# A change to a kernel

A Trainium2 kernel in raw Bass. Each change is traced through the code before it is run; then its result is given, and at the end why.

## The inputs

From the reference program:

~~~python
D_MODEL = 1024
BATCH = 1
SEQ = 512
DEPTH = 1
CHUNK = 64
Q_BLOCK = 128
A_HEADS = 8
A_HEAD_DIM = 64
A_WIDTH = A_HEADS * A_HEAD_DIM
B_HEADS = 8
B_Q_RANK = 256
B_KV_RANK = 128
B_NOPE = 64
B_ROPE = 32
B_V_DIM = 64
B_WIDTH = B_HEADS * B_V_DIM
ROPE_BASE = 10000.0
FFN_HIDDEN = 2816
NORM_EPS = 1e-6
NEG_INF = -1e30
IN_SIZES = (A_WIDTH, A_WIDTH, A_WIDTH, A_HEADS, B_Q_RANK, B_KV_RANK, B_ROPE, D_MODEL, D_MODEL)
IN_WIDTH = 3 * A_WIDTH + A_HEADS + B_Q_RANK + B_KV_RANK + B_ROPE + 2 * D_MODEL
NSA_HEADS = 16
NSA_KV_GROUPS = 2
NSA_HEADS_PER_GROUP = NSA_HEADS // NSA_KV_GROUPS
NSA_HEAD_DIM = 64
CMP_BLOCK = 32
CMP_STRIDE = 16
CMP_HIDDEN = 256
SLC_BLOCK = 64
SLC_TOPN = 16
WINDOW = 512
ROPE_THETA = 500000.0
ROPE_DIM = NSA_HEAD_DIM // 4
FORCED_SCORE = 1.0e4
RET_HEADS = 8
RET_KEY_DIM = 64
RET_VAL_DIM = 128
RET_CHUNK = 128
RET_ROPE_THETA = 10000.0
D_FF = 2816
EPS = 1e-6
GN_EPS = 1e-5
NEG_INF_2 = -1e30
NSA_Q_W = NSA_HEADS * NSA_HEAD_DIM
D_IN = sum(IN_WIDTHS)
def setup_inputs(seed=0):
    out = dict(first_inputs(seed))
    for name, value in second_inputs(seed + 1).items():
        if name != "x":
            out[name + "_2"] = value
    return out
def setup_inputs(seed=0):
    import zlib
    import numpy as np
    out = dict(_drawn_inputs(seed))
    spreads = {}
    factors = {'q_a_norm_g': 8.0,
     'kv_a_norm_g': 6.924,
     'b_gate': 8.0,
     'ffn1_norm_2': 5.867,
     'mix_norm_2': 4.389,
     'cmp_pos_emb_2': 52.201,
     'ret_gn_gain_2': 23.613,
     'ffn2_norm_2': 20.52,
     'final_norm_2': 22.416}
    for name, (base, spread) in spreads.items():
        noise = np.random.default_rng([zlib.crc32(name.encode()), seed]).standard_normal(out[name].shape)
        drawn = base * np.exp(spread * noise) if base else spread * noise
        out[name] = __import__('jax').numpy.asarray(drawn.astype(out[name].dtype))
    for name, factor in factors.items():
        out[name] = (out[name] * factor).astype(out[name].dtype)
    return out
~~~

## The kernel

This version passes the check below. Parts that the changes do not touch are left out, as marked.

~~~python
from contextlib import ExitStack
import numpy as np
import concourse.bass as bass
from concourse import mybir
P = 128
D = 1024
S = 512
KT = D // P
TB = S // P
FF = 2816
FT = FF // P
RING = 4
# ... lines 13 to 17 left out
KOFF = [sum(S - P * j for j in range(b)) for b in range(TB + 1)]
# ... lines 19 to 30 left out
STAGES = [
    ("b1_qk", 8), ("b1_c", 3), ("b1_fk", 1), ("b1_v", 4),
    ("b1_ga", 8), ("b1_up", 4), ("b1_gb", 8), ("b1_merge", 8), ("b1_out", 8), ("f0_in", 2 * FT), ("f0_down", FT),
    ("f1_in", 2 * FT), ("f1_down", FT),
    ("b2_cmp", 2), ("b2_v", 2), ("b2_g", 1), ("b2_w1_q", 16), ("b2_k", 2), ("b2_nsa", 32),
    ("b2_gm", 8), ("b2_merge", 16), ("b2_out", 8), ("f2_in", 2 * FT), ("f2_down", FT),
# ... lines 37 to 43 left out
COLS = {}
# ... lines 45 to 52 left out
def build_program(nc, stream, xt, cols, tables, rows, decays, pos, w2, out):
    top = ExitStack()
    with top:
# ... lines 56 to 84 left out
        H = S // 2
        HT = KT // 2
        h = sb("h", [P, FT * S], F32, A0)
        scaled_x = sb("scaled_x", [P, KT, S], F32, A0 + 12 * K)
        t_raw = sb("t_raw", [P, 4, HT, H], F32, A0 + 28 * K)
        t_hi = sb("t_hi", [P, 4, HT, H], F32R, A0 + 44 * K)
        t_lo = sb("t_lo", [P, 4, HT, H], F32R, A0 + 60 * K)
        down_hi = sb("down_hi", [P, 4, S], F32R, A0 + 60 * K)
        down_lo = sb("down_lo", [P, 4, S], F32R, A0 + 68 * K)
        s_hi = sb("s_hi", [P, 4, HT * P], F32R, A0 + 76 * K)
        s_lo = sb("s_lo", [P, 4, HT * P], F32R, A0 + 84 * K)
        hid = sb("hid", [P, S], F32, A0 + 92 * K)
        snaps = sb("snaps", [P, 4, H], F32, A0 + 92 * K)
        s_raw = sb("s_raw", [P, 2, 2, HT * P], F32, N0)
        silu = [sb(f"silu{n}", [P, S], F32, at * K) for n, at in enumerate((90, 94))]
# ... lines 100 to 132 left out
        def mm3(to, a_hi, a_lo, b_hi, b_lo, start=True, stop=True):
# ... lines 134 to 136 left out
        def mm2(to, both, first, second, start=True, stop=True):
            nc.tensor.matmul(to, both, first, start=start, stop=False, skip_group_check=True)
            return nc.tensor.matmul(to, both, second, start=False, stop=stop, skip_group_check=True)
        def tile_chunk(slot, to, b_hi, b_lo, at=0, tiles=KT, normed=None):
# ... lines 141 to 147 left out
        norm_sems = {k: sem(f"norm_{k}") for k in ("squared", "summed", "root", "recip", "scaled", "hi", "lo", "low", "added")}
        norms = dict.fromkeys(norm_sems, 0)
        def count_up(**added):
            before = dict(norms)
            for k, n in added.items():
# ... lines 153 to 179 left out
        def joint_gains(dve):
# ... lines 181 to 185 left out
            nc.vector.tensor_scalar(weights, weights, EPS, None, ALU.add).then_inc(gains_made, 1)
# ... lines 187 to 190 left out
        ffn_sems = {k: sem(f"ffn_{k}") for k in ("scaled", "silu", "product", "hi", "lo", "x", "done")}
        fin_sems = {k: sem(f"fin_{k}") for k in ("square", "added", "summed", "root", "scaled")}
        fin_out = sem("fin_out")
        fin_r = sb("fin_r", [P, S], F32, A0 + 96 * K)
        joint_sq = sb("joint_sq", [P, S], F32, A0 + 42 * K)
        xg_hi = sb("xg_hi", [P, KT, S], F32R, A0 + 16 * K)
        xg_lo = sb("xg_lo", [P, KT, S], F32R, A0 + 44 * K)
        ffns = [0]
        FIRST_BODY = 3
        BODIES = FT // 2 - FIRST_BODY
# ... lines 201 to 206 stand in the diff
            s, m, f = ffn_sems, norm_sems, fin_sems
            nb = count_up(squared=KT, summed=1, root=1, recip=1, hi=KT, low=KT, added=KT - 1)
            first_one, b = ffns[0] == 0, FT * ffns[0]
            x_before, done_before = KT * ffns[0], (KT - 1) * ffns[0]
            ffns[0] += 1
# ... lines 212 to 224 stand in the diff
                return 4 * i + (c0["gate"] + KT - 4 * FIRST_BODY + n)
            def combined(i, n):
                return 4 * i + (c0["gated"] - 4 * FIRST_BODY + n)
            def multiplied(i, n):
                return 5 * i + (pb - 5 * FIRST_BODY + n)
            def h_tile(i, t, half=None):
                if half is None:
                    return h[:, bass.ds(i * 2 * S + t * S, S)]
                return h[:, bass.ds(i * 2 * S + t * S + half * H, H)]
# ... lines 234 to 238 left out
            lb = count_up(squared=KT, added=KT - 3, summed=1, root=1, recip=1) if closing or opened else None
            ob = count_up(hi=KT, low=KT) if opened else None
            last_bank = banks[2] if opened else banks[0]
            def pe_part(pe):
                slots = []
                for j in range(2):
                    slots.append(ready(pe, first_in, j))
                    if j == 0:
                        pe.wait_ge(s["product"], b + 1)
# ... lines 248 to 261 left out
                slot = ready(pe, first_in, 2)
                pe.wait_ge(s["product"], b + 2)
                tile_chunk(slot, banks[2][:], xn_hi, xn_lo).then_inc(used, 1)
                slot = ready(pe, first_in, 3)
                for k in range(KT):
                    if k == KT - 2:
                        pe.wait_ge(m["added"], nb["added"] + KT - 1)
# ... lines 269 to 274 left out
                for j in range(8):
                    slot = ready(pe, first_in, 4 + j)
                    if j in (4, 6):
                        pe.wait_ge(s["product"], b + 3 + (j - 4) // 2)
                    tile_chunk(slot, banks[SECOND[j]][:], xn_hi, xn_lo).then_inc(used, 1)
                def block(to, a_hi, a_lo, b_hi, b_lo, start=True, stop=True):
                    for k in range(HT):
                        w = slice(k * P, (k + 1) * P)
                        last = mm3(to, a_hi[:, w], a_lo[:, w], b_hi[:, k, :], b_lo[:, k, :], start and k == 0,
                                   stop and k == HT - 1)
                    return last
                lower, upper, left, right = slice(0, HT), slice(HT, KT), slice(0, H), slice(H, S)
                a1, a2 = slice(0, HT * P), slice(HT * P, KT * P)
                to_x, to_y, to_z, to_w = (banks[n][:, 0:H] for n in (0, 1, 4, 5))
                with pe.Fori(FIRST_BODY, FT // 2) as i:
                    gate = ready(pe, first_in, 0, i, N_IN)
                    pe.wait_ge(s["product"], 2 * i + (b + 1))
# ... lines 292 to 295 left out
                    up = ready(pe, first_in, 1, i, N_IN)
                    pe.wait_ge(c["lo"], c0["lo"] + 4)
                    block(to_w, w_hi[:, up, a2], w_lo[:, up, a2], t_hi[:, C4], t_lo[:, C4]).then_inc(used, 1)
                    plain = ready(pe, first_in, 2, i, N_IN)
                    pe.wait_ge(s["product"], 2 * i + (b + 2))
# ... lines 301 to 304 left out
                    block(to_x, s_hi[:, S2], s_lo[:, S2], t_hi[:, C2], t_lo[:, C2], False, False).then_inc(m["scaled"], 1)
                    pe.wait_ge(c["lo"], part_made("lo", i, 2))
                    block(to_z, s_hi[:, S1], s_lo[:, S1], t_hi[:, C1], t_lo[:, C1], stop=False).then_inc(m["scaled"], 1)
# ... lines 308 to 311 left out
                    block(to_x, s_hi[:, S3], s_lo[:, S3], t_hi[:, C3], t_lo[:, C3], False).then_inc(m["scaled"], 1)
# ... lines 313 to 315 left out
                    slot = ready(pe, first_in, 3, i, N_IN)
                    tile_chunk(slot, banks[3][:], xn_hi, xn_lo).then_inc(used, 1)
                def down(j, k, start, stop, i=0, n=0):
                    pe.wait_ge(s["lo"], k + (b + 3))
                    slot = ready(pe, first_down, j, i, n)
                    for o in (range(KT) if stop else (4, 5, 6, 0, 1, 2, 3, 7)):
                        if start and o in (0, 2):
                            pe.wait_ge(s["product"], b + FT + 1 + o // 2)
# ... lines 324 to 331 left out
                if joint:
                    pe.wait_ge(f["added"], KT)
                    nc.tensor.matmul(banks[7][:], ones[:], fin_r[:], start=True, stop=True).then_inc(f["summed"], 1)
                for j in range(4):
                    down(j, j, j == 0, False)
                with pe.Fori(0, FT // 4 - 1) as i:
                    for j in range(4):
                        down(j + 4, i * 4 + (j + 4), False, False, i, N_DOWN)
                if not lb:
                    for j in range(FT // 4 * 4, FT):
                        down(j, j, False, j == FT - 1)
                    return
                slots = {}
                for j in (FT - 2, FT - 1):
                    pe.wait_ge(s["lo"], j + (b + 3))
                    slots[j] = ready(pe, first_down, j)
                for o in range(KT):
                    w = slice(o * P, (o + 1) * P)
                    for j in (FT - 2, FT - 1):
                        end = mm3(banks[o][:], w_hi[:, slots[j], w], w_lo[:, slots[j], w], down_hi[:, j % 4, :],
                                  down_lo[:, j % 4, :], False, j == FT - 1)
# ... lines 353 to 359 left out
            def last_scale(pe):
                pe.wait_ge(s["x"], x_before + 1)
                pe.wait_ge(m["added"], lb["added"] + KT - 2)
# ... lines 363 to 376 left out
            def last_sum(pe):
                pe.wait_ge(s["x"], x_before + (3 if opened else 1))
                pe.wait_ge(m["added"], lb["added"] + KT - 3)
# ... lines 380 to 385 left out
            def act_part(act):
                if joint:
                    act.wait_ge(gains_made, 4)
                for k in range(KT):
                    act.wait_ge(source_done[0], source_done[1] + k)
                    nc.scalar.activation(xn_hi[:, k, :], x[:, k, :], ACT.Identity,
                                         scale=col[:, gain + k:gain + k + 1]).then_inc(m["hi"], 1)
                ahead(high_part, act, first_in, 0)
                for k in range(KT):
                    if k == 2:
                        ahead(high_part, act, first_in, 1)
                    if k >= 4:
                        act.wait_ge(m["added"], nb["added"] + max(k - 4, 1))
                    weight = COLS["weights"] + k
                    nc.scalar.activation(squares[:, k % 4, :], x[:, k, :], ACT.Square,
                                         scale=col[:, weight:weight + 1] if joint else 1.0).then_inc(m["squared"], 1)
                ahead(high_part, act, first_in, 2)
                ahead(high_part, act, first_in, 3)
                for k in range(KT):
                    nc.scalar.activation(scaled_x[:, k, :], x[:, k, :], ACT.Identity,
                                         scale=col[:, gain + k:gain + k + 1]).then_inc(c["gate"], 1)
                act.wait_ge(m["summed"], nb["summed"] + 1)
                nc.scalar.activation(norm_r[:], banks[7][:], ACT.Sqrt,
                                     bias=col[:, COLS["eps2" if joint else "eps"]:COLS["eps2" if joint else "eps"] + 1],
                                     scale=1.0 / D).then_inc(m["root"], 1)
                def silu_of(t, scaled):
                    act.wait_ge(s["scaled"], scaled)
# ... lines 413 to 421 stand in the diff
                for t in range(2 * FIRST_BODY):
                    for j in AHEADS[t][:1]:
                        ahead(high_part, act, first_in, j)
                    silu_of(t % 2, 2 * t + 2 * b + 1)
                    for j in AHEADS[t][1:]:
                        ahead(high_part, act, first_in, j)
                    if t in (2, 3):
                        for n in range(2 * (t - 2), 2 * (t - 1)):
                            t_high(n, n)
                with act.Fori(FIRST_BODY, FT // 2) as i:
                    ahead(high_part, act, first_in, 0, i, N_IN)
                    act.wait_ge(c["gated"], combined(i, 0))
# ... lines 434 to 437 left out
                    finished(act, first_in, 1, i, N_IN)
                    snap(1, 5, i)
                    ahead(high_part, act, first_in, 1, i, N_IN)
                    s_high(S3, i)
                    s_high(S4, i)
                    ahead(high_part, act, first_in, 2, i, N_IN)
# ... lines 444 to 447 left out
                    ahead(high_part, act, first_in, 3, i, N_IN)
                    silu_of(1, 4 * i + (2 * b + 1))
                    silu_of(0, 4 * i + (2 * b + 2))
                def down_high(j, k):
                    act.wait_ge(s["product"], k + (b + 3))
                    nc.scalar.activation(down_hi[:, j % 4, :], h[:, bass.ds(k * S, S)], ACT.Copy).then_inc(s["hi"], 1)
                act.wait_ge(m["scaled"], pb + 5 * BODIES)
                for j in range(2):
                    down_high(j, j)
                if joint:
                    act.wait_ge(f["summed"], 1)
                    nc.scalar.activation(fin_r[:], banks[7][:], ACT.Sqrt, bias=col[:, COLS["eps"]:COLS["eps"] + 1],
                                         scale=1.0 / D).then_inc(f["root"], 1)
                with act.Fori(0, FT // 4) as i:
# ... lines 462 to 465 left out
                if lb:
                    eps = col[:, COLS["eps"]:COLS["eps"] + 1]
                    nc.scalar.activation(small[:, 0:1], eps, ACT.Sqrt)
                    for k in range(KT):
                        act.wait_ge(s["x"], x_before + k + 1)
                        if k >= 4:
                            act.wait_ge(m["added"], lb["added"] + max(k - 4, 1))
                        nc.scalar.activation(squares[:, k % 4, :], x[:, k, :], ACT.Square).then_inc(m["squared"], 1)
                        if opened:
                            nc.scalar.activation(xg_hi[:, k, :], x[:, k, :], ACT.Identity,
                                                 scale=col[:, opened + k:opened + k + 1]).then_inc(m["hi"], 1)
# ... lines 477 to 480 left out
                    nc.scalar.activation(root, of, ACT.Sqrt, bias=eps, scale=1.0 / D).then_inc(m["root"], 1)
            def stream_down(eng, part):
                with eng.Fori(0, FT // 4) as i:
                    for j in range(4):
                        ahead(part, eng, first_down, j, i, N_DOWN)
            def last_of_stream(eng, part):
                for j in range(FT // 4 * 4, FT):
                    ahead(part, eng, first_down, j)
            def dve_part(dve):
                if first_one:
                    dve.sem_inc(s["product"], 2)
                for k in range(KT):
                    dve.wait_ge(m["hi"], nb["hi"] + k + 1)
                    nc.vector.scalar_tensor_tensor(xn_lo[:, k, :], x[:, k, :], col[:, gain + k:gain + k + 1],
                                                   xn_hi[:, k, :], ALU.mult, ALU.subtract).then_inc(m["low"], 1)
                for j in range(4):
                    ahead(low_part, dve, first_in, j)
                dve.wait_ge(m["root"], nb["root"] + 1)
                nc.vector.reciprocal(norm_r[:], norm_r[:]).then_inc(m["recip"], 1)
# ... lines 500 to 512 stand in the diff
                def joined(to, bank, n):
                    nc.vector.tensor_tensor(to, banks[bank][:, 0:H], snaps[:, n], ALU.add).then_inc(c["gated"], 1)
                for t in range(2 * FIRST_BODY):
                    first, second = ((0, 1), (2, 3), (4, 5), (6, 7), (0, 1), (2, 3))[t]
                    to = h[:, t * S:(t + 1) * S]
                    dve.wait_ge(s["product"], t + b + 1)
                    finished(dve, first_in, 2 * t)
                    normed(silu[t % 2][:], first, 0)
                    for j in AHEADS[t][:1]:
                        ahead(low_part, dve, first_in, j)
                    finished(dve, first_in, 2 * t + 1)
                    normed(to, second, 0)
                    gated(to, t % 2, 2 * (t + b) + 2, t + b + 1)
                    for j in AHEADS[t][1:]:
                        ahead(low_part, dve, first_in, j)
# ... lines 528 to 530 left out
                with dve.Fori(FIRST_BODY, FT // 2) as i:
                    ahead(low_part, dve, first_in, 0, i, N_IN)
                    s_low(S2, i)
                    s_low(S1, i)
                    dve.wait_ge(s["product"], 2 * i + (b + 2))
                    finished(dve, first_in, 0, i, N_IN)
                    dve.wait_ge(c["gate"], snapped(i, 1))
                    joined(silu[0][:, 0:H], 1, 0)
                    ahead(low_part, dve, first_in, 1, i, N_IN)
                    s_low(S3, i)
                    s_low(S4, i)
                    ahead(low_part, dve, first_in, 2, i, N_IN)
                    ahead(low_part, dve, first_in, 3, i, N_IN)
                    finished(dve, first_in, 2, i, N_IN)
                    normed(silu[1][:], 2, 0)
                    dve.wait_ge(m["scaled"], multiplied(i, 5))
                    dve.wait_ge(c["gate"], snapped(i, 4))
                    joined(silu[0][:, H:S], 4, 2)
                    dve.wait_ge(c["gated"], combined(i, 2))
                    nc.vector.tensor_tensor(silu[0][:], silu[0][:], norm_r[:], ALU.mult).then_inc(s["scaled"], 1)
                    joined(h_tile(i, 0, 0), 0, 1)
# ... lines 552 to 558 stand in the diff
                stream_down(dve, low_part)
                if joint:
                    dve.wait_ge(f["root"], 1)
                    nc.vector.reciprocal(fin_r[:], fin_r[:]).then_inc(f["root"], 1)
                    dve.wait_ge(f["root"], 2)
                    for k in range(KT):
                        at = joint + k
                        nc.vector.scalar_tensor_tensor(x[:, k, :], x[:, k, :], col[:, at:at + 1], fin_r[:], ALU.mult,
                                                       ALU.mult).then_inc(f["scaled"], 1)
                    dve.wait_ge(f["scaled"], KT)
                last_of_stream(dve, low_part)
                for k in range(KT):
                    if k < KT - 1:
                        dve.wait_ge(s["done"], done_before + k + 1)
                    else:
                        finished(dve, first_down, FT - 1)
                    nc.vector.scalar_tensor_tensor(x[:, k, :], banks[k][:], factor, x[:, k, :],
                                                   ALU.mult, ALU.add).then_inc(s["x"], 1)
# ... lines 577 to 600 left out
            def squares_to(dve, k):
                dve.wait_ge(m["squared"], lb["squared"] + k + 1)
                if k > 1:
                    dve.wait_ge(m["added"], lb["added"] + k - 1)
                nc.vector.tensor_tensor(total_sq, squares[:, 0, :] if k == 1 else total_sq, squares[:, k % 4, :],
                                        ALU.add).then_inc(m["added"], 1)
            def pool_part(pool):
                if first_one:
                    pool.sem_inc(s["lo"], 2)
                pool.wait_ge(m["low"], nb["low"] + KT)
                for k in range(1, KT):
                    pool.wait_ge(m["squared"], nb["squared"] + k + 1)
                    if k > 1:
                        pool.wait_ge(m["added"], nb["added"] + k - 1)
                    nc.gpsimd.tensor_tensor(total_sq, squares[:, 0, :] if k == 1 else total_sq, squares[:, k % 4, :],
                                            ALU.add).then_inc(m["added"], 1)
                def raw_of(first):
# ... lines 618 to 632 stand in the diff
                def square_added(k, n):
                    nc.gpsimd.tensor_tensor(joint_sq[:], x[:, k, :], x[:, k, :], ALU.mult).then_inc(f["square"], 1)
# ... lines 635 to 640 stand in the diff
                t1, t3, t2, t4 = (t_raw[:, n] for n in range(4))
                nc.gpsimd.tensor_tensor(t1, b12, b11, ALU.subtract).then_inc(c["sum"], 1)
                nc.gpsimd.tensor_tensor(t3, b22, b12, ALU.subtract).then_inc(c["sum"], 1)
                pool.wait_ge(c["sum"], c0["sum"] + 2)
                nc.gpsimd.tensor_tensor(t2, b22, t1, ALU.subtract).then_inc(c["sum"], 1)
                pool.wait_ge(c["sum"], c0["sum"] + 3)
                nc.gpsimd.tensor_tensor(t4, b21, t2, ALU.subtract).then_inc(c["sum"], 1)
                pool.wait_ge(m["added"], nb["added"] + KT - 1)
                raw_of(first_in + 4 * FIRST_BODY)
# ... lines 650 to 661 stand in the diff
                    pool.wait_ge(s["hi"], k + (b + 1))
                    nc.gpsimd.tensor_tensor(down_lo[:, j % 4, :], h[:, bass.ds(k * S, S)], down_hi[:, j % 4, :],
                                            ALU.subtract).then_inc(s["lo"], 1)
                for j in range(2):
                    down_low(j, j)
                with pool.Fori(0, FT // 4) as i:
                    for j in range(4):
                        down_low(j + 2, i * 4 + (j + 2))
            recip_done = (m["recip"], lb["recip"] + 1) if lb else None
# ... lines 671 to 739 left out
        def attention(q_raw, k_raw, v_raw, y_tile, scale, latent, fg):
# ... lines 741 to 842 left out
            def exps(act, h, blocks):
                act.wait_ge(s["negated"], h + 1 + z["negated"])
                for qb in blocks:
                    at = prob[:, h % 2, scores_rows(qb)]
                    n = 4 * (h % 2) + qb
                    nc.scalar.activation(at, at, ACT.Exp, bias=neg_top[:, n:n + 1], scale=scale,
# ... lines 849 to 853 left out
            def joined(dve, h):
# ... lines 855 to 857 left out
                nc.vector.tensor_tensor(y1[r, to, :], y1[r, to, :], banks[6 + h % 2][r, :], ALU.add).then_inc(s["out"], 1)
# ... lines 859 to 883 left out
            def biased(dve, h):
                for place_of, qb in enumerate(SCORE_ORDER):
# ... lines 886 to 892 left out
                    nc.vector.tensor_tensor_reduce(prob[:, h % 2, scores_rows(qb)], score_bank(qb), bias, 1.0, -3.0e38,
                                                   ALU.add, ALU.max, top_s[:, n:n + 1]).then_inc(s["biased"], 1)
                dve.wait_ge(s["biased"], 4 * h + 4 + z["biased"])
                n = 4 * (h % 2)
                nc.vector.tensor_scalar(neg_top[:, n:n + 4], top_s[:, n:n + 4], -scale, None,
# ... lines 898 to 906 left out
                    nc.vector.tensor_scalar(at, at, inverse[:, n:n + 1], None, ALU.mult).then_inc(s["scaled"], 1)
# ... lines 908 to 942 left out
        def mixer1():
# ... lines 944 to 946 left out
            nb = count_up(squared=KT, summed=1, root=1, recip=1, hi=KT, low=KT, added=KT - 1)
# ... lines 948 to 962 left out
            def pe_part(pe):
                pair_by_parts(pe, fq, (banks[0], banks[1]), xn_hi, xn_lo, (m["hi"], nb["hi"]), (m["low"], nb["low"]))
                for j in range(2, 8):
# ... lines 966 to 968 left out
                    for k in range(KT):
                        if j == 3 and k == KT // 2:
                            pe.wait_ge(m["added"], nb["added"] + KT - 1)
# ... lines 972 to 1069 left out
            def act_part(act):
                for k in range(KT):
# ... lines 1072 to 1075 left out
                    nc.scalar.activation(xn_hi[:, k, :], x[:, k, :], ACT.Identity,
                                         scale=col[:, COLS["mix1"] + k:COLS["mix1"] + k + 1]).then_inc(m["hi"], 1)
                for k in range(KT):
                    if k in (4, 6):
                        ahead(high_part, act, fq, k // 2 - 2)
                    if k >= 4:
                        act.wait_ge(m["added"], nb["added"] + max(k - 4, 1))
# ... lines 1083 to 1086 left out
                nc.scalar.activation(norm_r[:], banks[7][:], ACT.Sqrt, bias=col[:, COLS["eps"]:COLS["eps"] + 1],
                                     scale=1.0 / D).then_inc(m["root"], 1)
# ... lines 1089 to 1116 left out
                for n, width in enumerate((256, 128)):
                    act.wait_ge(m["summed"], b["summed"] + n + 1)
                    nc.scalar.activation(c_r[:, n, :], banks[1 + n][:], ACT.Sqrt, bias=col[:, COLS["eps"]:COLS["eps"] + 1],
                                         scale=1.0 / width).then_inc(m["root"], 1)
# ... lines 1121 to 1163 left out
            def dve_part(dve):
# ... lines 1165 to 1184 left out
                for j in range(8):
# ... lines 1186 to 1194 left out
                    if j == 3:
                        step(nc.vector.tensor_scalar(rope_c[r, :], rope_s[r, :], 1.0 / TWO_PI[3], MAGIC, ALU.mult, ALU.add))
                        step(nc.vector.tensor_scalar(rope_c[r, :], rope_c[r, :], MAGIC, None, ALU.subtract))
                    if 4 <= j < 7:
                        step(nc.vector.scalar_tensor_tensor(rope_s[r, :], rope_c[r, :], -TWO_PI[j - 4], rope_s[r, :],
                                                            ALU.mult, ALU.add))
                    if j == 7:
                        step(nc.vector.tensor_scalar(rope_s[r, :], rope_s[r, :], -PI_BELOW, PI_BELOW, ALU.max, ALU.min))
                for j in range(3):
# ... lines 1204 to 1209 left out
                    if j == 1:
                        step(nc.vector.tensor_scalar(rope_c[r, :], rope_c[r, :], -1.0, HALF_PI, ALU.mult, ALU.add))
# ... lines 1212 to 1219 left out
                nc.vector.tensor_scalar(forget[0:8, 0, :], forget[0:8, 0, :], col[0:8, COLS["bf"]:COLS["bf"] + 1], None,
                                        ALU.add).then_inc(a["f_dve"], 1)
# ... lines 1222 to 1281 left out
            def pool_part(pool):
                for k in range(1, KT):
                    pool.wait_ge(m["squared"], nb["squared"] + k + 1)
                    if k > 1:
                        pool.wait_ge(m["added"], nb["added"] + k - 1)
                    nc.gpsimd.tensor_tensor(total_sq, squares[:, 0, :] if k == 1 else total_sq, squares[:, k % 4, :],
                                            ALU.add).then_inc(m["added"], 1)
                pool.wait_ge(m["added"], nb["added"] + KT - 1)
# ... lines 1290 to 1345 left out
        merge_sems = {k: sem(f"merge_{k}") for k in ("y_hi", "y_lo", "gate", "gated", "sum", "hi", "lo", "x")}
        merges = dict.fromkeys(("y", "gate", "gated", "sum", "hi", "lo", "x"), 0)
        gates_in, x_back = [sem(f"gates_in{t}") for t in range(2)], sem("x_back")
        gates_n = [48, 32]
        def m1_temp(T, g):
            return m1_first[:, T, g, :] if T < 2 else m1_more[:, T - 2, g, :]
        def first_gates_to(pool, T):
            pool.dma_start(m1_first[:, T], g1_d[2 * T:2 * T + 2].rearrange("g p s -> p g s")).then_inc(gates_in[T], 16)
        def more_gates_to(pool, T):
            t = T // 2 % 2
            pool.wait_ge(gates_in[1 - t], 32 if T == 6 else 16)
            pool.dma_start(m1_more[:, T - 2:T], g1_d[2 * T:2 * T + 4].rearrange("(t g) p s -> p t g s", g=2)
                           ).then_inc(gates_in[1 - t], 16)
        def merged_out(pe, s, c0, fo, m_hi, m_lo, first_gated=0):
            slots = [ready(pe, fo, j) for j in range(2)]
            at_least(pe, s["gated"], first_gated, c0["gated"] + 4)
            for tiles in (range(KT - 1), range(KT - 1, KT)):
                for j in range(2):
                    for k in tiles:
                        if j == 0:
                            pe.wait_ge(s["lo"], c0["lo"] + 2 + k + 1)
                            pe.wait_ge(s["gated"], c0["gated"] + 4 + 2 * (k + 1))
# ... lines 1368 to 1372 left out
            for j in range(2, KT):
                slot = ready(pe, fo, j)
                pe.wait_ge(s["x"], j + 1 + c0["x"])
                tile_chunk(slot, banks[j % 4][:], m_hi, m_lo).then_inc(used, 1)
        def merge_one():
            s, c0 = merge_sems, dict(merges)
# ... lines 1379 to 1383 left out
            def pe_part(pe):
# ... lines 1385 to 1400 left out
                for T in range(2, KT):
                    slot = ready(pe, fm, T)
                    if T == 2:
                        pe.wait_ge(att_sems["lo"], atts["lo"])
                    if T == 3:
                        pe.wait_ge(att_sems["out"], atts["out"])
                    if T >= 4:
                        pe.wait_ge(s["gated"], c0["gated"] + 4 + 2 * (T - 3))
# ... lines 1409 to 1411 left out
            def act_part(act):
# ... lines 1413 to 1415 left out
                def high_of_sum(T):
                    act.wait_ge(s["sum"], T + 1 + c0["sum"])
                    nc.scalar.activation(m1_hi[:, T, :], m1_temp(T, 0), ACT.Copy).then_inc(s["hi"], 1)
                for T in range(KT):
                    ahead(high_part, act, fm, T)
                    act.wait_ge(gates_in[(0, 1, 0, 0, 1, 1, 0, 0)[T]], (16, 16, 32, 32, 32, 32, 48, 48)[T])
# ... lines 1422 to 1430 left out
            def dve_part(dve):
                dve.sem_inc(s["gated"], 4)
                for T in range(KT):
                    ahead(low_part, dve, fm, T)
                    dve.wait_ge(s["gate"], 2 * (T + 1) + c0["gate"])
                    finished(dve, fm, T)
                    for g in range(2):
                        nc.vector.tensor_tensor(m1_temp(T, g), m1_temp(T, g), banks[2 * (T % 4) + g][:], ALU.mult
                                                ).then_inc(s["gated"], 1)
                dve.sem_inc(s["x"], 4)
                dve.wait_ge(x_back, 16)
                for j in range(KT):
                    ahead(low_part, dve, fo, j)
                    finished(dve, fo, j)
                    nc.vector.tensor_tensor(x[:, j, :], x[:, j, :], banks[j % 4][:], ALU.add).then_inc(s["x"], 1)
            def pool_part(pool):
                pool.sem_inc(s["lo"], 2)
# ... lines 1448 to 1451 left out
                for T in range(KT):
                    if T == 2:
                        more_gates_to(pool, 6)
                    pool.wait_ge(s["gated"], 2 * (T + 1) + 4 + c0["gated"])
                    nc.gpsimd.tensor_tensor(m1_temp(T, 0), m1_temp(T, 0), m1_temp(T, 1), ALU.add).then_inc(s["sum"], 1)
                    pool.wait_ge(s["hi"], T + 1 + c0["hi"])
                    nc.gpsimd.tensor_tensor(m1_lo[:, T, :], m1_temp(T, 0), m1_hi[:, T, :], ALU.subtract).then_inc(s["lo"], 1)
# ... lines 1459 to 1535 left out
        def mixer2(n_mix2, x_done, last_sum, recip_done, opened):
# ... lines 1537 to 1561 left out
                            pe.wait_ge(norm_sems["hi"], opened["hi"] + k + 1)
# ... lines 1563 to 1730 left out
            def dve_part(dve):
# ... lines 1732 to 1735 left out
                for to, part, emb in block_sums(0):
                    nc.vector.tensor_tensor(to, part, emb, ALU.add).then_inc(t["blk"], 1)
# ... lines 1738 to 1744 left out
                for n in range(10):
# ... lines 1746 to 1773 left out
                    if n == 6:
# ... lines 1775 to 1780 left out
                        nc.vector.tensor_tensor(kc_raw[:], kc_raw[:], kc_sw[:], ALU.add).then_inc(t["kc"], 1)
# ... lines 1782 to 1785 left out
            def pool_part(pool):
# ... lines 1787 to 1792 left out
                for n, (to, part, emb) in enumerate(block_sums(1)):
                    pool.wait_ge(t["blk"], 8 + n)
                    nc.gpsimd.tensor_tensor(to, part, emb, ALU.add).then_inc(t["blk"], 1)
                pool.wait_ge(t["blk"], 16)
                for n in range(10):
# ... lines 1798 to 1804 left out
                    if n >= 2:
                        nc.gpsimd.tensor_tensor(nqk[:, n - 2, :], nqk[:, n - 2, :], swapped[:, n % 2, :],
                                                ALU.add).then_inc(q["done"], 1)
                    else:
                        for g in range(2):
                            r, tile = slice(64 * g, 64 * g + 64), 2 * n + 8 + g
                            nc.gpsimd.tensor_tensor(nqk[r, tile, :], nqk[r, tile, :], swapped[r, n % 2, :],
                                                    ALU.add).then_inc(q["done"], 1)
# ... lines 1813 to 1829 left out
        def sparse_attention(start):
# ... lines 1831 to 2001 left out
            def compressed_exps(act, i, j):
                act.wait_ge(s["c_dve"], 11 * (2 * i + j) + 5)
                nc.scalar.activation(csc[:, j], csc[:, j], ACT.Exp, scale=0.125).then_inc(s["c_exp"], 1)
# ... lines 2005 to 2150 left out
                    nc.vector.tensor_scalar(at, at, inverse[:, n:n + 1], None, ALU.mult).then_inc(s["scaled"], 1)
# ... lines 2152 to 2158 left out
            def dve_part(dve):
# ... lines 2160 to 2166 left out
                def joined(i, j):
# ... lines 2168 to 2170 left out
                    nc.vector.tensor_tensor(a_raw[r, i, :], a_raw[r, i, :], banks[6][r, :], ALU.add).then_inc(s["out"], 1)
# ... lines 2172 to 2225 left out
            def pool_part(pool):
                pool.wait_ge(q["done"], 12)
                for i in range(8):
# ... lines 2229 to 2240 left out
                    nc.gpsimd.tensor_tensor(r_qk[:, i, :], r_qk[:, i, :], r_swap[:], ALU.add).then_inc(s["r_done"], 1)
# ... lines 2242 to 2248 left out
        def retention(nsa):
# ... lines 2250 to 2332 left out
            def act_part(act):
# ... lines 2334 to 2339 left out
                def rooted(h):
                    act.wait_ge(s["var"], h + 1)
                    at_least(act, s["done"], h)
                    nc.scalar.activation(gn_r[:], banks[5][:], ACT.Sqrt, bias=col[:, COLS["gneps"]:COLS["gneps"] + 1],
                                         scale=1.0 / P).then_inc(s["root"], 1)
# ... lines 2345 to 2352 left out
                def high_out(act, k):
                    act.wait_ge(s["gated"], k + 1)
# ... lines 2355 to 2396 left out
            def dve_part(dve, joined):
# ... lines 2398 to 2407 left out
                def normalise(h):
# ... lines 2409 to 2417 left out
                    nc.vector.tensor_tensor(r_raw[:, h, :], r_raw[:, h, :], gr_silu[:, h, :], ALU.mult
                                            ).then_inc(s["gated"], 1)
# ... lines 2420 to 2472 left out
        def merge_two(ret, r_low):
            s, c0 = merge_sems, dict(merges)
# ... lines 2475 to 2487 left out
            def pe_part(pe):
# ... lines 2489 to 2494 left out
                for n in range(4, N):
                    T, branch = tile_of(n)
                    slot = ready(pe, fm, n)
                    if T >= 4:
                        pe.wait_ge(s["gated"], n - 8 + 1 + 4 + c0["gated"])
                    tile_chunk(slot, banks[BANKS[T % 4][branch]][:], *((a_hi, a_lo), (r_hi, r_lo))[branch]).then_inc(used, 1)
                merged_out(pe, s, c0, fo, m2_hi, m2_lo, 12)
            def act_part(act):
                def high_of_sum(T):
                    act.wait_ge(s["sum"], T + 1 + c0["sum"])
                    nc.scalar.activation(m2_hi[:, T, :], m2_temps[:, T, 0, :], ACT.Copy).then_inc(s["hi"], 1)
                for n in range(N):
# ... lines 2507 to 2509 left out
                    act.wait_ge(gates_in[T // 2 % 2], 32 * (T // 4 + 1) + second_n[T // 2 % 2])
# ... lines 2511 to 2521 left out
            def dve_part(dve):
                dve.sem_inc(s["gated"], 4)
                for n in range(N):
# ... lines 2525 to 2527 left out
                    dve.wait_ge(s["gate"], n + 1 + c0["gate"])
                    finished(dve, fm, n)
                    nc.vector.tensor_tensor(m2_temps[:, T, branch, :], m2_temps[:, T, branch, :],
                                            banks[BANKS[T % 4][branch]][:], ALU.mult).then_inc(s["gated"], 1)
                dve.sem_inc(s["x"], 4)
                dve.wait_ge(x_back, 16 + 16)
                for j in range(KT):
                    ahead(low_part, dve, fo, j)
                    finished(dve, fo, j)
                    nc.vector.tensor_tensor(x[:, j, :], x[:, j, :], banks[j % 4][:], ALU.add).then_inc(s["x"], 1)
            def pool_part(pool):
                pool.sem_inc(s["lo"], 2)
                pool.wait_ge(gm_saved, 16 * KT)
                pool.wait_ge(ga_saved, 16 * KT)
                def second_gates_to(T):
                    t = T // 2 % 2
                    if T >= 4:
                        pool.wait_ge(gates_in[t], 32 + second_n[t])
                    for g, dram in enumerate((ga_d, gm_d)):
                        pool.dma_start(m2_temps[:, T:T + 2, g, :], dram[T:T + 2].rearrange("t p s -> p t s")
                                       ).then_inc(gates_in[t], 16)
                for T in (0, 2):
                    second_gates_to(T)
                for T in range(KT):
                    if T in (1, 3):
                        second_gates_to(T + 3)
                    pool.wait_ge(s["gated"], summands(T))
                    nc.gpsimd.tensor_tensor(m2_temps[:, T, 0, :], m2_temps[:, T, 0, :], m2_temps[:, T, 1, :],
                                            ALU.add).then_inc(s["sum"], 1)
                    pool.wait_ge(s["hi"], T + 1 + c0["hi"])
# ... lines 2558 to 2572 left out
        def _(sp):
            sp.dma_start(col[:], cols[:, P:2 * P]).then_inc(col_in, 16)
            for piece in range(4):
                if piece % 2 == 0:
                    sp.dma_start(w_raw[:, piece // 2, :], stream[piece // 2]).then_inc(loaded[piece // 2], 16)
# ... lines 2578 to 2584 left out
            with sp.Fori(1, CHUNKS // 2) as i:
                for slot in range(2):
                    sp.wait_ge(split_lo, 2 * i + (slot - 1))
                    sp.dma_start(w_raw[:, slot, :], stream[2 * i + slot]).then_inc(loaded[slot], 16)
            if CHUNKS % 2:
                sp.wait_ge(split_lo, CHUNKS - 2)
                sp.dma_start(w_raw[:, 0, :], stream[CHUNKS - 1]).then_inc(loaded[0], 16)
# ... lines 2592 to 2733 left out
~~~

## The check

Each version is built for the chip and then run in the instruction-level simulator with its race detector on. The run must end, and the outputs must be finite and agree with the reference within bounds. A version can fail by a data race, a semaphore race, a deadlock, NaN or inf, wrong values, a read of memory that it has not written, or a refusal by the build. The simulator fills memory that was never written with NaN and refuses most reads of bytes that still belong to an earlier tile.

## Change 1, to the kernel above

~~~diff
--- before.py
+++ after.py
@@ -201,6 +201,8 @@
         C1, C3, C2, C4 = range(4)
         S2, S1, S3, S4 = range(4)
         S_AT = ((0, 0), (1, 1), (1, 0), (0, 1))
+        S_DONE = ((0, 3), (0, 2), (1, 2), (0, 4))
+        T_SIGN = (-1.0, 1.0, -1.0, -1.0)
         assert BODIES == KT
         def feed_forward(name, factor, gain, source_done, banks_free, joint=None, closing=None, opened=None):
             first_in, first_down = FIRST[f"{name}_in"], FIRST[f"{name}_down"]
@@ -212,13 +214,13 @@
             N_IN, N_DOWN = 4, 4
             c, c0 = merge_sems, dict(merges)
             for k, n in (("sum", 4), ("hi", 4), ("lo", 4), ("gate", KT), ("gated", 0)):
-                merges[k] += n + 4 * BODIES
+                merges[k] += n + (0 if k == "sum" else 4 * BODIES)
             pb = count_up(scaled=5 * BODIES)["scaled"]
             gates_loaded = list(gates_n)
             for g in range(2):
-                gates_n[g] += 16 * BODIES
-            def summed(i, n=4):
-                return 4 * i + (c0["sum"] + 4 - 4 * FIRST_BODY + n)
+                gates_n[g] += (64, 32)[g] * BODIES
+            def landed(i, g, n):
+                return (64, 32)[g] * i + (gates_loaded[g] - (64, 32)[g] * FIRST_BODY + 16 * n)
             def part_made(k, i, n):
                 return 4 * i + (c0[k] + 4 - 4 * FIRST_BODY + n)
             def snapped(i, n):
@@ -413,9 +415,9 @@
                     nc.scalar.activation(silu[t][:], silu[t][:], ACT.Silu).then_inc(s["silu"], 1)
                 def t_high(n, order):
                     act.wait_ge(c["sum"], c0["sum"] + order + 1)
-                    nc.scalar.activation(t_hi[:, n], t_raw[:, n], ACT.Copy).then_inc(c["hi"], 1)
+                    nc.scalar.activation(t_hi[:, n], t_raw[:, n], ACT.Identity, scale=T_SIGN[n]).then_inc(c["hi"], 1)
                 def s_high(n, i):
-                    act.wait_ge(c["sum"], summed(i))
+                    act.wait_ge(gates_in[S_DONE[n][0]], landed(i, *S_DONE[n]))
                     nc.scalar.activation(s_hi[:, n], s_of(n), ACT.Copy).then_inc(c["hi"], 1)
                 def snap(n, bank, i):
                     nc.scalar.activation(snaps[:, n], banks[bank][:, 0:H], ACT.Copy).then_inc(c["gate"], 1)
@@ -500,13 +502,14 @@
                 dve.wait_ge(m["recip"], nb["recip"] + 1)
                 def normed(to, bank, count):
                     nc.vector.tensor_tensor(to, banks[bank][:], norm_r[:], ALU.mult).then_inc(s["scaled"], 1)
-                def gated(to, t, scaled, silus):
+                def gated(to, t, scaled, silus, sign=1.0):
                     dve.wait_ge(s["scaled"], scaled)
                     dve.wait_ge(s["silu"], silus)
-                    nc.vector.tensor_tensor(to, silu[t][:], to, ALU.mult).then_inc(s["product"], 1)
+                    nc.vector.scalar_tensor_tensor(to, silu[t][:], sign, to, ALU.mult, ALU.mult).then_inc(s["product"], 1)
                 def t_low(n):
                     dve.wait_ge(c["hi"], c0["hi"] + n + 1)
-                    nc.vector.tensor_tensor(t_lo[:, n], t_raw[:, n], t_hi[:, n], ALU.subtract).then_inc(c["lo"], 1)
+                    nc.vector.scalar_tensor_tensor(t_lo[:, n], t_raw[:, n], T_SIGN[n], t_hi[:, n], ALU.mult, ALU.subtract
+                                                   ).then_inc(c["lo"], 1)
                 def s_low(n, i):
                     dve.wait_ge(c["hi"], part_made("hi", i, n + 1))
                     nc.vector.tensor_tensor(s_lo[:, n], s_of(n), s_hi[:, n], ALU.subtract).then_inc(c["lo"], 1)
@@ -552,7 +555,7 @@
                     joined(h_tile(i, 0, 1), 0, 3)
                     dve.wait_ge(c["gated"], combined(i, 4))
                     nc.vector.tensor_tensor(h_tile(i, 0), h_tile(i, 0), norm_r[:], ALU.mult).then_inc(s["scaled"], 1)
-                    gated(h_tile(i, 0), 0, 4 * i + (2 * b + 3), 2 * i + (b + 2))
+                    gated(h_tile(i, 0), 0, 4 * i + (2 * b + 3), 2 * i + (b + 2), -1.0)
                     finished(dve, first_in, 3, i, N_IN)
                     normed(h_tile(i, 1), 3, 0)
                     gated(h_tile(i, 1), 1, 4 * i + (2 * b + 4), 2 * i + (b + 1))
@@ -618,15 +621,16 @@
                     for g in range(2):
                         pool.dma_start(s_raw[:, g].rearrange("p h w -> p (h w)"), stream[first + g]).then_inc(gates_in[g], 16)
                 def sums(i):
-                    for g in range(2):
-                        pool.wait_ge(gates_in[g], 16 * i + (gates_loaded[g] + 16 * (1 - FIRST_BODY)))
                     a11, a12, a21, a22 = (s_raw[:, g, half, :] for g in range(2) for half in range(2))
-                    nc.gpsimd.tensor_tensor(a22, a21, a22, ALU.add).then_inc(c["sum"], 1)
-                    nc.gpsimd.tensor_tensor(a21, a11, a21, ALU.subtract).then_inc(c["sum"], 1)
-                    pool.wait_ge(c["sum"], summed(i, 2))
-                    nc.gpsimd.tensor_tensor(a11, a22, a11, ALU.subtract).then_inc(c["sum"], 1)
-                    pool.wait_ge(c["sum"], summed(i, 3))
-                    nc.gpsimd.tensor_tensor(a12, a12, a11, ALU.subtract).then_inc(c["sum"], 1)
+                    gate_11, up_21 = (stream[4 * i + (first_in + g)][:, 0:HT * P] for g in range(2))
+                    pool.wait_ge(gates_in[0], landed(i, 0, 1))
+                    pool.wait_ge(gates_in[1], landed(i, 1, 1))
+                    pool.dma_start(a22, up_21, accum_op=ALU.add).then_inc(gates_in[0], 16)
+                    pool.dma_start(a21, gate_11, accum_op=ALU.add).then_inc(gates_in[1], 16)
+                    pool.wait_ge(gates_in[0], landed(i, 0, 2))
+                    pool.dma_start(a11, a22, accum_op=ALU.add).then_inc(gates_in[0], 16)
+                    pool.wait_ge(gates_in[0], landed(i, 0, 3))
+                    pool.dma_start(a12, a11, accum_op=ALU.add).then_inc(gates_in[0], 16)
                 def next_raw(i):
                     pool.wait_ge(c["lo"], part_made("lo", i, 4))
                     raw_of(4 * i + (first_in + 4))
@@ -635,6 +639,7 @@
                     pool.wait_ge(f["square"], n)
                     pool.wait_ge(f["added"], n)
                     nc.gpsimd.tensor_tensor(fin_r[:], fin_r[:], joint_sq[:], ALU.add).then_inc(f["added"], 1)
+                    pool.wait_ge(f["added"], n + 1)
                 pool.wait_ge(c["gate"], c0["gate"] + KT)
                 b11, b12 = (scaled_x[:, 0:HT, at:at + H] for at in (0, H))
                 b21, b22 = (scaled_x[:, HT:KT, at:at + H] for at in (0, H))
@@ -650,12 +655,12 @@
                 sums(FIRST_BODY)
                 if joint:
                     nc.gpsimd.tensor_tensor(fin_r[:], x[:, 0, :], x[:, 0, :], ALU.mult).then_inc(f["added"], 1)
-                    with pool.Fori(FIRST_BODY, FIRST_BODY + KT - 1) as i:
+                    for i in range(FIRST_BODY, FIRST_BODY + KT - 1):
                         next_raw(i)
                         square_added(i + (1 - FIRST_BODY), i + (1 - FIRST_BODY))
                         sums(i + 1)
                 else:
-                    with pool.Fori(FIRST_BODY, FT // 2 - 1) as i:
+                    for i in range(FIRST_BODY, FT // 2 - 1):
                         next_raw(i)
                         sums(i + 1)
                 def down_low(j, k):
~~~

### Trace

1. The diff, in order.
   - `S_DONE` and `T_SIGN` are new tables. `merges["sum"]` grows by 4 per feed-forward instead of 4 + 4*BODIES.
   - `gates_n` grows by (64, 32) per body. `summed` becomes `landed`.
   - `t_high` gets a sign scale. `s_high` waits on `gates_in`.
   - `gated` and `t_low` become `scalar_tensor_tensor`, and h tile 0 of each body gets sign -1.
   - `sums` turns four Pool tensor operations into four accumulating DMAs on `s_raw`.
   - `square_added` gains a wait. Two Pool `Fori` loops become Python loops.

2. Algebra: do plain additions still give gate and up? The old S1 = a21+a22, S3 = a11-a21, S2 = S1-a11, S4 = a12-S2. The new S1 = a21+a22, S3' = a21+a11, S2' = S1+a11, S4' = a12+S2'. From `C1, C3, C2, C4 = range(4)`, the signs are -T1, +T3, -T2, -t4, with T1 = b12-b11, T3 = b22-b12, T2 = b22-T1, t4 = b21-T2.
   - Gate left: a11 b11 + a12 b21, unchanged.
   - Gate right: a11 b11 - S2'T2 - S1 T1 + S4' b22. The a11 terms give b11-b22+b12-b11+b22 = b12, a12 gives b22, and a21 and a22 each give 0. The sign is positive.
   - Up left: a11 b11 - S2'T2 + S3'T3 - a22 t4. a11 gives 0, a21 gives -b11, a22 gives -b21. Negated.
   - Up right: a11 b11 - S2'T2 + S3'T3 - S1 T1. a21 gives -b12, a22 gives -b22, a11 gives 0. Negated.

   Gate is intact and up is wholly negated.

3. Is the negation undone on the right tile? `joined` fills both halves of `silu[0]` (gate) and of `h_tile(i, 0)` (up). `gated(h_tile(i, 0), ..., -1.0)` forms (silu * -1) * up, which restores the sign. `h_tile(i, 1)` comes from full chunks in banks 2 and 3 and keeps sign 1.0. The first six tiles also use the default. Some product lines are left out; the printed pairings S2 with C2, S1 with C1, S3 with C3 and a22 with C4 fit.

4. `t_low` forms `t_raw*T_SIGN - t_hi`, and `t_hi` rounds `T_SIGN*t_raw`, so hi+lo is the signed value. `t_raw` itself stays unsigned, so Pool's t2 and t4, computed from t1 and t2, are undisturbed. `xn_lo` already uses the same instruction with an F32R second input. All operands lie in SBUF and start at partition 0, in one quadrant.

5. `landed` counts. For i=3, g=0 it is loaded+16n; for i=4 it is loaded+64+16n; for i=10 it is loaded+448+16n, ending at loaded+512 = 64*8. For g=1 the end is loaded+224+32 = loaded+256 = 32*8.
   - Increments on `gates_in[0]` per body: raw load, a22, a11, a12 = 64. On `gates_in[1]`: raw load, a21 = 32. Both agree with `gates_n`.
   - In f0 the start values are 48 and 32, the totals of the first merge's gate loads. The line that sets `second_n` in `merge_two` is left out.

6. `S_DONE` against `S_AT`: S2 lies at (0,0)=a11, ready at (0,3). S1 lies at (1,1)=a22, ready at (0,2). S3 lies at (1,0)=a21, ready at (1,2). S4 lies at (0,1)=a12, ready at (0,4). Every tag names the DMA that finishes its block.

7. Can two accumulates collide? The Trainium skill's DMA page says that an accumulate reads its destination and writes it later, and that the same queue does not order DMAs. Both raw loads are awaited before a22 and a21 start; these two write different halves and take their second operand from DRAM, so neither reads the other. `pool.wait_ge(gates_in[0], landed(i, 0, 2))` precedes the a11 DMA, which reads a22. `landed(i, 0, 3)` precedes the a12 DMA, which reads a11. ScalarE may read a22 or a11 meanwhile, which is a read beside a read.

8. Can an increment meet the wrong wait? On `gates_in[0]` only one DMA is in flight at a time. On `gates_in[1]` the a21 increment may still be pending when Pool moves on. `next_raw(i)` waits for `c["lo"]` at four parts; those need all four `hi` parts, and `s_high(S3)` waited for (1,2), `s_high(S4)` for (0,4). The next raw load is therefore issued only when 64 and 32 have arrived, and after both readers of `s_raw` are done. The DMAs use full multiples of 16.

9. Operand legality: an accumulate must be issued from GpSimd, and it is. Source and destination are [128, 512]; `s_raw` is F32, and no line printed here gives the stream another type. Each run is 512 elements. `stream[4*i + first_in + g]` is the chunk that `raw_of(4*i + first_in)` loaded: for i=3, `first_in+12`; for i=4, `raw_of(4*3+first_in+4)` = `first_in+16`, equal. The slice `0:HT*P` is a11 for g=0 and a21 for g=1.

10. Loop trips: joint runs i=3..9, and so does the other branch (FT//2-1 = 10). With the prologue, `sums` covers bodies 3..10, eight in all. The consumers' `Fori(3, 11)` matches.

11. What did the removed Pool increments order? `joint_sq` at A0+42K shares bytes with the end of `t_raw` (28K..44K) and with h tile 21 (42K..44K).
    - Against `t_raw`: `next_raw(3)` waits for `c["lo"]` beyond the four t parts, before the first square.
    - Against tile 21, written by VectorE in body 10: the last square and add run at i=9, k=7. Formerly the S sums' increments came after them. Now VectorE is released by DMAs, whose completion does not by itself prove that the preceding Pool add finished. The added `pool.wait_ge(f["added"], n + 1)` stands before `sums(i + 1)`: at n=7 it waits for 8, so the read of `joint_sq` is complete before body 10's accumulating DMAs start.
    - The initial square gives `f["added"]` 1, so n=1..7 waits for 2..8, all reachable. PE's wait for KT=8 still holds.

12. Remaining `c["sum"]` users: Pool's t waits at +2 and +3, `t_high` up to +4, and later merges start from `merges["sum"]`, now +4. Four increments occur. Before h tile 6 (12K) overwrites `scaled_x`, t4 is covered by `t_high(3)` and the t lows. An unseen use of `summed` cannot be judged.

13. Reuse of `s_raw` after body 10: ScalarE has waited for (0,4) and (1,2) before `down_high`, and Pool's `down_low` waits on `s["hi"]`. No cyclic wait appears: Pool's DMA waits depend only on DMAs it has already issued.

14. Forecast: no fault is found. The riskiest access is the a12 accumulate reading a11, closed by `landed(i, 0, 3)`; next is `joint_sq` over h tile 21, closed by the new `f["added"]` wait. Residual doubt lies in the omitted product lines and `second_n`. The version should pass.

Verdict before the run: it passes the check (chance of passing: 84 in 100).

### Result

The version passed the check. It also gave the right result on a Trainium2 chip.

## Why change 1 passed

A near version failed with a data race:

~~~text
RaceCondition: Single-core race (core 0)
WRITE(h_67) without proper synchronization with prior op READ(joint_sq_82) which is Pool instruction #254, but this WRITE is only synchronized with Pool instructions through #253.
Prior Instruction I-16735 :  PL TensorTensor wait:S[fin_square]>=7 out=[dt.float32@fin_r_81_set:[[512, 128], [1, 512]]] in=[dt.float32@fin_r_81_set:[[512, 128], [1, 512]], dt.float32@joint_sq_82_set:[[512, 128], [1, 512]]] op=AluOpType.add  update:S[fin_added]++1
[cut]
~~~

From that version to this one:

~~~diff
--- before.py
+++ after.py
@@ -636,8 +636,9 @@
                     raw_of(4 * i + (first_in + 4))
                 def square_added(k, n):
-                    pool.wait_ge(f["added"], n)
                     nc.gpsimd.tensor_tensor(joint_sq[:], x[:, k, :], x[:, k, :], ALU.mult).then_inc(f["square"], 1)
                     pool.wait_ge(f["square"], n)
+                    pool.wait_ge(f["added"], n)
                     nc.gpsimd.tensor_tensor(fin_r[:], fin_r[:], joint_sq[:], ALU.add).then_inc(f["added"], 1)
+                    pool.wait_ge(f["added"], n + 1)
                 pool.wait_ge(c["gate"], c0["gate"] + KT)
                 b11, b12 = (scaled_x[:, 0:HT, at:at + H] for at in (0, H))
~~~

The place most easily broken is `joint_sq`, at `A0 + 42 * K`. Its 2 KiB are also the last tile of `h` (tile 21, 42K to 44K), which VectorE writes in body 10. Before the change, Pool tensor operations in `sums(i + 1)` followed the last add and raised `c["sum"]`, so their increments could carry that order onward. Now VectorE is released through accumulating DMAs. The Trainium skill's GPSIMD page says completion gates only what waits on the instruction's semaphore, so issuing a DMA after an add does not prove that the add has finished.

The new `pool.wait_ge(f["added"], n + 1)` closes this. At n=7 it waits for 8 before `sums(10)` issues its DMAs. `s_high` waits for those DMAs, `s_low` for `s_high`, and VectorE writes the tile afterwards.

The near version waited for `n` before the square and for nothing after the add. Its message names the add that waits on `S[fin_square]>=7`, Pool #254, reading `joint_sq_82`. The `h_67` write was synchronized only through #253, likely the square that `f["square"]` covers. The writer is cut from the message; it is likely body 10's write of `h_tile(i, 1)`. The rule comes from the message and that page, the overlap from the code.

The trace in hindsight. The forecast was right. Step 11 decided it: it found the overlap with tile 21, saw that DMAs now release VectorE, and closed it with the wait for 8 at n=7. The near version's message shows exactly that pair of buffers. Recounted: i=3 to 9 gives n=1 to 7 and waits for 2 to 8; `gates_in` gains 512 and 256 per feed-forward; the signs give gate intact and up negated. Steps 3, 5 and 12 left doubts on omitted lines: the remaining products, `second_n`, and any other use of `summed`. The correct result in the simulator and on the chip settles them for this test. The legality of the four accumulating DMAs in step 9 is settled likewise.

To carry over. When Pool compute instructions that raised a semaphore are replaced by DMAs issued from Pool, list the earlier Pool reads that those increments ordered. Check that Pool waits for the last such read to complete before it issues the DMA that releases the overwriting engine.
